# A change to a kernel

A Trainium2 kernel in raw Bass. Each change is traced through the code before it is run; then its result is given, and at the end why.

## The inputs

From the reference program:

~~~python
D_MODEL = 1024
BATCH = 1
SEQ = 1024
DEPTH = 1
DEC_BATCH = 8
DEC_SEQ = 4
PAST_LEN = 256
PAGE_SIZE = 128
SSM_WIDTH = D_MODEL // 2
SSM_GROUP_CH = 16
N_SSM_GROUPS = SSM_WIDTH // SSM_GROUP_CH
SSM_STATE = 64
HEAD_DIM = 64
HEADS_PER_GROUP = D_MODEL // 256
WINDOWS = (128, 512, 2048)
DILATIONS = (1, 4, 16)
N_ATTN_GROUPS = len(WINDOWS)
ATTN_QKV_WIDTH = N_ATTN_GROUPS * HEADS_PER_GROUP * HEAD_DIM
ATTN_OUT_WIDTH = HEADS_PER_GROUP * HEAD_DIM
IN_PROJ_WIDTH = SSM_WIDTH + 3 * ATTN_QKV_WIDTH
N_EXPERT_GROUPS = 4
EXPERTS_PER_GROUP = 8
N_EXPERTS = N_EXPERT_GROUPS * EXPERTS_PER_GROUP
TOP_K_IN_GROUP = 2
EXPERT_FF = D_MODEL // 4
RMS_EPS = 1e-6
NEG_INF = -1e30
kernel_name = "hybrid_s5_dilated_attn_hmoe_step"
~~~

The reference program's inputs, by name, type and shape:

~~~text
x_prompt: float32 [1, 1024, 1024]
x_sample: float32 [8, 4, 1024]
cache_k_w128: float32 [1, 8, 128, 4, 64]
cache_v_w128: float32 [1, 8, 128, 4, 64]
cache_k_w512: float32 [1, 8, 256, 4, 64]
cache_v_w512: float32 [1, 8, 256, 4, 64]
cache_k_w2048: float32 [1, 8, 256, 4, 64]
cache_v_w2048: float32 [1, 8, 256, 4, 64]
state_ssm_re: float32 [1, 8, 32, 64]
state_ssm_im: float32 [1, 8, 32, 64]
c_prompt: float32 [1, 1024]
c_sample: float32 [8, 1024]
w_ada: float32 [1, 1024, 6144]
b_ada: float32 [1, 6144]
g_norm_mix: float32 [1, 1024]
g_norm_ffn: float32 [1, 1024]
g_final: float32 [1024]
w_in: float32 [1, 1024, 2816]
ssm_a_re: float32 [1, 32, 64]
ssm_a_im: float32 [1, 32, 64]
ssm_b_re: float32 [1, 32, 64, 16]
ssm_b_im: float32 [1, 32, 64, 16]
ssm_c_re: float32 [1, 32, 16, 64]
ssm_c_im: float32 [1, 32, 16, 64]
ssm_log_step: float32 [1, 32]
ssm_d: float32 [1, 512]
w_glu: float32 [1, 512, 512]
w_br_ssm: float32 [1, 512, 1024]
w_br_attn: float32 [1, 256, 1024]
w_mgate: float32 [1, 1024, 2048]
b_mgate: float32 [1, 2048]
w_out: float32 [1, 1024, 1024]
w_router_grp: float32 [1, 1024, 4]
b_router_grp: float32 [1, 4]
w_router_exp: float32 [1, 1024, 32]
b_router_exp: float32 [1, 32]
w_exp_gate: float32 [1, 32, 1024, 256]
w_exp_up: float32 [1, 32, 1024, 256]
w_exp_down: float32 [1, 32, 256, 1024]
~~~

## The kernel

This version passes the check below. Parts that the changes do not touch are left out, as marked.

~~~python
import math
from contextlib import ExitStack
import numpy as np
import concourse.bass as bass
from concourse import mybir
ALU = mybir.AluOpType
ACT = mybir.ActivationFunctionType
AX = mybir.AxisListType
F32 = mybir.dt.float32
I32 = mybir.dt.int32
U32 = mybir.dt.uint32
P = 128
D = 1024
KT = D // P
SEQ = 1024
DEC_B, DEC_T = 8, 4
NS = DEC_B * DEC_T
N = SEQ + NS
TT = SEQ // P
NT = TT + 1
# ... lines 21 to 23 left out
GROUPS = 3
# ... lines 25 to 31 left out
NE, NG, EPG, FF = 32, 4, 8, 256
# ... lines 33 to 46 left out
WB = 256
# ... lines 48 to 51 left out
        self.sem, self.n = sem, 0
    def step(self, eng, ins):
        self.n += 1
        ins.then_inc(self.sem, 1)
        eng.wait_ge(self.sem, self.n)
def build(nc, I, O, scratch):
    ctx = ExitStack()
    with ctx:
        def sb(name, shape, dt=F32, stack=ctx):
            return stack.enter_context(nc.sbuf_tensor(name, shape, dt))
        front_sems = []
        def sem(name):
            if front_sems is not None:
                s = nc.alloc_semaphore(name)
                front_sems.append(s)
                return s
            return ctx.enter_context(nc.semaphore(name))
        ident = sb("ident", [P, P])
        band_mask = sb("band_mask", [P, 2 * P])
        pair_mask = sb("pair_mask", [P, P])
# ... lines 72 to 77 left out
        v_mem = sb("v_new", [P, 3 * WB])
# ... lines 79 to 82 left out
        big = sb("big", [P, 19584])
# ... lines 84 to 87 left out
        psum = ctx.enter_context(nc.psum_tensor("psum", [P, 8, 512], F32))
# ... lines 89 to 161 left out
        with ExitStack() as st:
# ... lines 163 to 212 left out
            with nc.Block() as block:
                @block.sync
                def _(sp):
# ... lines 216 to 218 left out
                    sp.dma_start(xr[0:NS, TT, :], I["x_sample"].rearrange("b t d -> (b t) d")).then_inc(s_xrow[1], 16)
                    for n, blk in enumerate(order):
                        if n >= RING:
# ... lines 222 to 224 left out
                            elif old in QK:
                                sp.wait_ge(s_pr, nth[QK.index(old), "P3"])
# ... lines 227 to 274 left out
                def _(pe):
# ... lines 276 to 281 left out
                    nc.tensor.transpose(bank[0][:, 256:336], p_rows[:, :], ident[0:80, 0:80]).then_inc(s_ct, 1)
# ... lines 283 to 425 left out
                    for n in range(order.index(("v", 0)), len(order)):
# ... lines 427 to 432 left out
                        if kind == "v":
                            for t in range(NT):
# ... lines 435 to 437 left out
                                if e in v_unit:
                                    pe.wait_ge(s_vt, v_unit.index(e) + 1)
# ... lines 440 to 470 left out
                def _(act):
# ... lines 472 to 481 left out
                    for part, tiles in enumerate((range(4), range(4, NT))):
# ... lines 483 to 487 left out
                        act.sem_inc(s_ssq, 1)
# ... lines 489 to 532 left out
                def _(dve):
# ... lines 534 to 543 left out
                    def copy_ada(b):
# ... lines 545 to 559 left out
                        if b % 4 == 3:
                            dve.sem_inc(s_vready, 1)
# ... lines 562 to 641 left out
                    dve.sem_inc(s_modv, 1)
# ... lines 643 to 655 left out
                    def modulate_samples():
# ... lines 657 to 659 left out
                        V.tensor_tensor(h_s, h_s, mod_t[:, 0:8, 1:9].unsqueeze(3).to_broadcast(per_seq), ALU.add).then_inc(s_hmd, 1)
# ... lines 661 to 752 left out
        with ExitStack() as st:
# ... lines 754 to 760 left out
            with nc.Block() as block:
# ... lines 762 to 788 left out
                def _(pe):
# ... lines 790 to 817 left out
                    def u_step(i):
# ... lines 819 to 832 left out
                        pe.wait_ge(s_uc, TT + half)
# ... lines 834 to 881 left out
                def _(dve):
                    V = nc.vector
                    for i in range(NU + 1):
                        if i < NU:
# ... lines 886 to 898 left out
                            V.tensor_reduce(o_sb[:, i % OB, :, HD].rearrange("p (k r) -> p r k", r=2),
                                            s_sb[:, i % 2, :, 0:w], AX.X, ALU.max, negate=True).then_inc(s_nm, 1)
                        if i < U_STEPS:
                            t, half = i // 2, i % 2
                            if t == TT:
                                dve.wait_ge(s_uu, TT + half + 1)
# ... lines 905 to 965 left out
                def _(sp):
# ... lines 967 to 972 left out
                    for u, (g, t) in enumerate(att):
# ... lines 974 to 977 left out
                        if u == 2 * TT:
                            sp.wait_ge(s_uu, TT)
# ... lines 980 to 1025 left out
        s_kc, s_vc = [sem(f"cache_k{g}_loaded") for g in range(GROUPS)], [sem(f"cache_v{g}_loaded") for g in range(GROUPS)]
# ... lines 1027 to 1051 left out
        with ExitStack() as st:
# ... lines 1053 to 1079 left out
            with nc.Block() as block:
# ... lines 1081 to 1143 left out
                def _(pe):
# ... lines 1145 to 1159 left out
                    T_.transpose(bank[3][:, 0:48], par_rows[:, :], ident[0:48, 0:48]).then_inc(s_pt4, 1)
# ... lines 1161 to 1170 left out
                    for g in range(GROUPS):
# ... lines 1172 to 1200 left out
                        nc.tensor.transpose(bank[1][0:NS, 256:256 + P], p2[:, DK[g]:DK[g] + NS], ident[:, :]).then_inc(s_ptp, 1)
                        fill(f"values{g}")
                        pe.wait_ge(s_pte, g + 1)
                        pe.wait_ge(s_vc[g], 16 * (KB[g] if g < 2 else 16))
# ... lines 1205 to 1228 left out
                def _(dve):
# ... lines 1230 to 1241 left out
                    V.tensor_copy(par_rows[32:48, :].rearrange("p (r s) -> p r s", r=2),
                                  ls[32:48, :].unsqueeze(2).to_broadcast([16, 2, SSM_S])).then_inc(s_dtr, 1)
# ... lines 1244 to 1250 left out
                    dve.sem_inc(s_a3, 1)
# ... lines 1252 to 1260 left out
                    dve.sem_inc(s_a3, 1)
# ... lines 1262 to 1266 left out
                    dve.sem_inc(s_cah, 1)
                    co, si, mag = sm[:, 7, :], sm[:, 8, :], sm[:, 5, :]
                    def powers():
# ... lines 1270 to 1283 left out
                        dve.sem_inc(s_pw, 1)
# ... lines 1285 to 1310 left out
                    bb_re, bb_im = (bb[:, i].unsqueeze(2).to_broadcast(sh4) for i in range(2))
# ... lines 1312 to 1332 left out
                    def e_table(stop):
# ... lines 1334 to 1339 left out
                        while e_width[0] < min(stop, NCH):
# ... lines 1341 to 1343 left out
                            cmul(e_re[:, :, w_:2 * w_], e_im[:, :, w_:2 * w_], e_re[:, :, 0:w_], e_im[:, :, 0:w_],
                                 turn_of[0][0].unsqueeze(2).to_broadcast(sh), turn_of[0][1].unsqueeze(2).to_broadcast(sh), t_)
# ... lines 1346 to 1349 left out
                    for g in range(GROUPS):
# ... lines 1351 to 1364 left out
                        V.tensor_reduce(d_sb[:, HD:HD + 1], s2[:, 0:wd], AX.X, ALU.max, negate=True).then_inc(s_nx, 1)
# ... lines 1366 to 1376 left out
                    V.memset(merge[1][:, TT - 5].rearrange("p g h d -> p (g h d)"), 1.0).then_inc(s_clr, 1)
# ... lines 1378 to 1380 left out
                    for m_, (_, t0, t1) in zip(merge, MERGE):
                        nm = m_[:, :, :, :, HD]
                        c.step(dve, V.tensor_reduce(lo[:, t0:t1, :], nm.rearrange("p t g h -> p t h g"), AX.X, ALU.min))
                        c.step(dve, V.tensor_tensor(small[0][:, t0:t1], nm, lo[:, t0:t1, :].unsqueeze(2).to_broadcast([P, t1 - t0, GROUPS, HEADS]),
                                                    ALU.subtract))
                    dve.sem_inc(s_dif, 1)
# ... lines 1387 to 1389 left out
                    c.step(dve, V.tensor_reduce(tm[:, :, :], small[0][:, :, :, :].rearrange("p t g h -> p t h g"), AX.X, ALU.add))
                    c.step(dve, V.reciprocal(tm[:, :, :], tm[:, :, :]))
                    c.step(dve, V.tensor_tensor(small[0][:, :, :, :], small[1][:, :, :, :],
                                                tm[:, :, :].unsqueeze(2).to_broadcast([P, NT, GROUPS, HEADS]), ALU.mult))
                    for m_, (_, t0, t1) in zip(merge, MERGE):
                        flat = m_.rearrange("p t g h d -> p (t g h) d")[:, :, 0:HD]
                        c.step(dve, V.tensor_tensor(flat, flat, small[0][:, t0:t1].rearrange("p t g h -> p (t g h)").unsqueeze(2)
# ... lines 1397 to 1400 left out
                    dve.sem_inc(s_mrg, 1)
# ... lines 1402 to 1474 left out
        s_lgt, s_lgc, s_lgst = (sem("late_gate_in_psum"), sem("late_gate_ready"), [sem(f"late_gate_stored{i}") for i in range(2)])
        with ExitStack() as st:
# ... lines 1477 to 1489 left out
            with nc.Block() as block:
# ... lines 1491 to 1534 left out
                def _(act):
                    A = nc.scalar
                    late_done = [0]
                    def late(n):
                        for i in range(late_done[0], late_done[0] + n):
# ... lines 1540 to 1543 left out
                            A.activation(g_late[:, i % 2, :], bank[LATE_BANK[i]][:, 0:CW], ACT.Identity, bias=prm_t[:, 64 + x:65 + x]).then_inc(s_lgc, 1)
                            act.wait_ge(s_lgc, i + 1)
# ... lines 1546 to 1595 left out
                def _(pe):
                    T_ = nc.tensor
                    late_done = [0]
                    def late(n):
                        for i in range(late_done[0], late_done[0] + n):
# ... lines 1601 to 1603 left out
                            if same:
                                pe.wait_ge(s_lgc, same[-1] + 1)
# ... lines 1606 to 1610 left out
                    for i in range(8):
                        if i >= 2:
                            pe.wait_ge(s_ue, i - 1)
                        for j in range(4):
                            m = T_.transpose(bank[i % 2][:, j * P:(j + 1) * P],
                                             u_rows[:, 4 * i + j, :, :].rearrange("p j c -> p (j c)"), ident[:, :])
                        m.then_inc(s_ut, 1)
                    def turn_u_samples():
                        pe.wait_ge(s_usl, 16 * 2 * DEC_T)
                        pe.wait_ge(s_ue, 7)
                        for g in range(SSM_G):
                            m = T_.transpose(bank[0][:, 16 * g:16 * g + 16], us[:, g, :, :].rearrange("p j c -> p (j c)"), ident[0:16, 0:16])
# ... lines 1623 to 1644 left out
                    def turn(n):
                        if n >= 2:
                            pe.wait_ge(s_we, n - 1)
                        for i, b_ in enumerate((ba_re, ba_im)):
                            m = T_.transpose(bank[4 + n % 2][:, i * P:(i + 1) * P], b_[:, n, :, :].rearrange("p j c -> p (j c)"), ident[:, :])
# ... lines 1650 to 1667 left out
                    def turn_y(ct):
                        pe.wait_ge(s_ye, ct + 1)
                        for x in (2 * ct, 2 * ct + 1):
                            if x >= 2:
                                pe.wait_ge(s_yte, x - 1)
                            for j in range(4):
                                m = T_.transpose(bank[6 + x % 2][:, j * P:(j + 1) * P],
                                                 y_rows[:, 4 * (x % 2) + j, 4 * ct:4 * ct + 4].rearrange("p n r c -> p (n r c)"), ident[:, :])
                            m.then_inc(s_yt, 1)
                    for q in range(4):
# ... lines 1678 to 1680 left out
                        if q == 1:
                            pe.wait_ge(s_lgc, 12 + SCAN_FILL)
# ... lines 1683 to 1716 left out
                    for ct in range(4):
                        for i in range(DEC_T):
                            m = T_.transpose(bank[2][:, (ct * DEC_T + i) * 8:(ct * DEC_T + i) * 8 + 8],
                                             ys[:, i, 4 * ct:4 * ct + 4].rearrange("p n r c -> p (n r c)"), ident[0:8, 0:8])
                    m.then_inc(s_yt, 1)
                    pe.wait_ge(s_fin, 1)
                    for i, v_ in enumerate((v_re, v_im)):
                        T_.transpose(bank[3][0:SP2, i * P:(i + 1) * P], v_[:, :, NCH], ident[:, :])
                    for i in range(2):
                        m = T_.transpose(bank[3][:, (2 + i) * P:(3 + i) * P], fs[:, i, :, :].rearrange("p b n -> p (b n)"), ident[:, :])
# ... lines 1727 to 1744 left out
                def _(dve):
# ... lines 1746 to 1762 left out
                    V.tensor_tensor(d_eye, d_row.rearrange("p (g c) -> p g c", g=SSM_G),
                                    ident[0:SSM_C, 0:SSM_C].unsqueeze(1).to_broadcast([SSM_C, SSM_G, SSM_C]), ALU.mult).then_inc(s_deye, 1)
# ... lines 1765 to 1769 left out
                    for q in range(4):
# ... lines 1771 to 1791 left out
                        dve.sem_inc(s_x, 1)
                    sh = [P, SP2, DEC_B]
                    a4r, a4i = (pw[:, i, DEC_T, :].unsqueeze(2).to_broadcast(sh) for i in range(2))
# ... lines 1795 to 1799 left out
                    dve.sem_inc(s_fin, 1)
# ... lines 1801 to 1828 left out
        x2 = h_t[:, 0:TT * D].rearrange("p (t d) -> p t d", t=TT)
        x2_s = big[0:NS, 6208:6208 + D]
        def x2_of(t):
            return x2[:, t, :] if t < TT else x2_s
# ... lines 1833 to 1894 left out
        row_bias = sb("router_bias", [P, NG + NE])
        limits = sb("expert_limits", [P, 3, NE])
        cap, first, over = (limits[:, i, :] for i in range(3))
        idx = sb("idx", [P, 1], I32)
# ... lines 1899 to 1909 stand in the diff
        ov_place = sb("overflow_place", [P, PAIRS, P])
        ov_block = sb("overflow_block", [P, PAIRS, 2, OVB])
        w_gu_sb = [sb(f"w_gate_up{i}", [P, KT * 2 * FF]) for i in range(2)]
        seq, tri, ones = band_mask[:, 0:P], band_mask[:, P:2 * P], pair_mask[:, :]
        w_r = dec_mask[1][:, :].rearrange("p (k e) -> p k e", k=KT)
# ... lines 1915 to 1925 left out
        l_gu, l_dn = w_gu[(NE - 1) % GSLOTS], w_dn[(NE - 1) % DSLOTS]
        lx, lx_t, ly, lsil, lhid, lhid_t = xg[1], x_t[1], y_e[1], sil[1], hid[1], hid_t[1]
# ... lines 1928 to 1941 left out
        logits = take(NT, NG + NE)
        gmax, gsum, vmin, l1, l2, e2, w1 = (take(W) for _ in range(7))
        eg, eq4, ohg = (take(W, NG) for _ in range(3))
        lsel, masked, eq8 = (take(W, EPG) for _ in range(3))
        oh = [take(W, EPG) for _ in range(2)]
        prod = take(W, NG, EPG)
        both, earlier = take(NT, NE), take(NT, NE)
        pos, full = take(W, NE), take(W, NE)
        picked = take(2, W, NE)
# ... lines 1951 to 1958 left out
        cnt, blocks, incl, start = (ovp[:, NE * i:NE * (i + 1)] for i in range(4))
# ... lines 1960 to 1962 left out
        ov_prod = ovp[:, 256:256 + NT * NE].rearrange("p (t e) -> p t e", t=NT)
        total = sb("members", [P, NE])
# ... lines 1965 to 1973 left out
        LAST = [(sum(CAP[:e + 1]) // CHUNK - 1) // 4 for e in range(NE - 1)]
# ... lines 1975 to 1977 left out
        s_ht5, s_hc5, s_lg, s_lgc = (sem("h2_t_in_psum"), sem("h2_t_copied"), sem("logits_in_psum"), sem("logits_ready"))
        s_h2s = [sem(f"h2_rows_stored{i}") for i in range(2)]
        s_io6, s_tri, s_shift, s_ex = sem("iotas_ready"), sem("triangle_ready"), sem("shifted_logits"), sem("exponentials")
# ... lines 1981 to 1993 left out
        s_lseen, s_lst = sem("loop_turn_seen"), sem("last_rows_stored")
# ... lines 1995 to 1999 left out
        s_lfl, s_rc8 = sem("loop_first_cleared"), sem("x3_root_inverted")
# ... lines 2001 to 2005 left out
        def load_gate_up(sp, e):
            i, _ = use_of(e, GSLOTS)
            for a, name in enumerate(("w_exp_gate", "w_exp_up")):
                sp.dma_start(w_gu[i][:, a].rearrange("p k f -> p (k f)"), I[name][0, e].rearrange("(p k) f -> p (k f)", p=P)).then_inc(s_wgu[i], 16)
        def load_down(sp, e):
# ... lines 2011 to 2018 stand in the diff
        s_add = sem("rows_added_by_vector")
# ... lines 2020 to 2026 stand in the diff
        def down_bank(b, f):
            return bank[4 + f] if b < ROUNDS - 1 else bank[(1, 7)[f]]
        PAIR = [psum[:, i:i + 2, :] for i in (0, 2, 6, 4)]
        sq8 = ring_all[:, 0:D]
# ... lines 2031 to 2036 stand in the diff
        with nc.Block() as block:
            @block.sync
            def _(sp):
# ... lines 2040 to 2042 left out
                for t in range(TT):
                    sp.dma_start(x2[:, t, :], I["x_prompt"][0, t * P:(t + 1) * P, :]).then_inc(s_xr5[min(t, 1)], 16)
                sp.dma_start(w_r[:, :, 0:NG], I["w_router_grp"][0].rearrange("(k p) e -> p k e", p=P)).then_inc(s_rt, 16)
                sp.dma_start(w_r[:, :, NG:NG + NE], I["w_router_exp"][0].rearrange("(k p) e -> p k e", p=P)).then_inc(s_rt, 16)
                sp.dma_start(x2_s, I["x_sample"].rearrange("b t d -> (b t) d")).then_inc(s_xs5, 16)
                sp.dma_start(row_bias[:, 0:NG], I["b_router_grp"].to_broadcast([P, NG])).then_inc(s_rb, 16)
                sp.dma_start(row_bias[:, NG:NG + NE], I["b_router_exp"].to_broadcast([P, NE])).then_inc(s_rb, 16)
                for i, v in enumerate(("gain2", "shift2")):
                    sp.dma_start(vec_cols[:, i, :], scratch["vector_p"][:, VEC_COL[v]:VEC_COL[v] + D].rearrange("o (k p) -> p (o k)", p=P),
                                 allow_slow_non_contiguous=True).then_inc(s_vc, 16)
                load_gate_up(sp, 0)
                load_down(sp, 0)
                sp.wait_ge(s_h2, 2)
                load_down(sp, 1)
# ... lines 2057 to 2073 stand in the diff
                        load_gate_up(sp, e + 1)
                    sp.wait_ge(s_dn, LAST[e - DSLOTS] + 1)
                    load_down(sp, e)
                sp.wait_ge(s_gup, LAST[NE - 1 - GSLOTS] + 1)
                sp.wait_ge(s_dn, LAST[NE - 1 - DSLOTS] + 1)
                turns = loop_turns(sp)
                with sp.Fori(0, turns) as n:
                    e = sp.value_load(blk_i[0:1, bass.ds(n, 1)], min_val=0, max_val=NE - 1)
# ... lines 2082 to 2087 left out
                    for t in ADD_ORDER:
                        for rows, s_rows, row0 in ((gr, s_fa, 0), (gs, s_fb, TOKENS)):
                            sp.dma_start(rows[t][0:rows_of(t), :], scratch["expert_rows"][row0 + t * P:row0 + t * P + rows_of(t), :]).then_inc(s_rows[t], 16)
                    sp.wait_ge(s_ldn, n + 1)
                    for a, t in enumerate(ADD_ORDER):
                        sp.wait_ge(s_y8, NT * n + a + 1)
                        dst = O["y_p"][0, t * P:(t + 1) * P, :] if t < TT else O["y_s"].rearrange("b t d -> (b t) d")
                        sp.dma_start(dst, gr[t][0:rows_of(t), :]).then_inc(s_os8, 16)
                    sp.wait_ge(s_os8, 16 * NT * n + 16 * NT)
                    sp.sem_inc(s_lseen, 1)
            @block.gpsimd
            def _(pool):
# ... lines 2100 to 2106 left out
                c.step(pool, G.memset(ones, 1.0))
                G.affine_select(out=tri, in_=tri, compare_op=ALU.is_gt, fill=0.0, base=0,
                                pattern=[[1, P]], channel_multiplier=-1).then_inc(s_tri, 1)
# ... lines 2110 to 2141 left out
                def loop_block(n, column):
# ... lines 2143 to 2147 left out
                    pool.sem_inc(s_lseen, 1)
# ... lines 2149 to 2152 left out
                    pool.sem_inc(s_lseen, 1)
# ... lines 2154 to 2159 left out
            def _(pe):
# ... lines 2161 to 2187 left out
                def turn_h2(i):
# ... lines 2189 to 2192 left out
                    for k in range(KT):
                        m = T_.transpose(bank[4 + k // 4][:, (k % 4) * P:(k % 4) * P + r], h2_row[i % 2][0:r, k * P:(k + 1) * P], ident[0:r, 0:r])
                    m.then_inc(s_ht5, 1)
                def route(i):
                    r = rows_of(TILES[i])
                    pe.wait_ge(s_hc5, i + 1)
                    if i == 0:
# ... lines 2200 to 2216 stand in the diff
                    for k in range(4 * f, 4 * f + 4):
                        m = T_.transpose(bank[4 + f][:, (k % 4) * P:(k % 4 + 1) * P], x2[:, TILES[NT - 1], k * P:(k + 1) * P], ident[:, :])
                    m.then_inc(s_ht5, 1)
                def route_last():
                    pe.wait_ge(s_wrs, 1)
                    pe.wait_ge(s_lgc, NT - 1)
# ... lines 2223 to 2237 left out
                def rank(g):
                    a, b = PARTS[g]
                    pe.wait_ge(s_cnt, g + 1)
                    if g == 0:
                        pe.wait_ge(s_tri, 1)
                    f = "p t e -> p (t e)"
                    T_.matmul(RANK[g], tri, both[:, a:b, :].rearrange(f), start=True, stop=False)
                    T_.matmul(RANK[g], ones, earlier[:, a:b, :].rearrange(f), start=False, stop=True).then_inc(s_rank, 1)
# ... lines 2246 to 2252 left out
                for i in range(NT):
# ... lines 2254 to 2265 left out
                        turn_h2(i - 1)
                    if i != 2:
                        out_block(i, 2)
# ... lines 2269 to 2275 stand in the diff
                    if i == 6:
                        rank(0)
                    if i == 7:
# ... lines 2279 to 2284 left out
                def turn_x(b):
# ... lines 2286 to 2289 left out
                    for k in range(KT):
                        m = T_.transpose(bank[2 + k // 4][:, (k % 4) * P:(k % 4 + 1) * P], xg[i][:, k:D:KT], ident[:, :])
# ... lines 2292 to 2310 left out
                def turn_hid(b):
# ... lines 2312 to 2314 left out
                    for k in range(2):
                        m = T_.transpose(bank[6][:, k * P:(k + 1) * P], hid[b % 2][:, k * P:(k + 1) * P], ident[:, :])
# ... lines 2317 to 2336 left out
                def members():
                    pe.wait_ge(s_map, 2)
                    T_.matmul(MEMBERS, ones, total[:, :], start=True, stop=True).then_inc(s_rank, 1)
# ... lines 2340 to 2353 left out
                def turn_loop_x(n):
                    pe.wait_ge(s_lxg, 16 * (n + 1))
                    for k in range(KT):
                        m = T_.transpose(bank[2 + k // 4][:, (k % 4) * P:(k % 4 + 1) * P], lx[:, k:D:KT], ident[:, :])
# ... lines 2358 to 2363 left out
                with pe.Fori(0, turns) as n:
# ... lines 2365 to 2370 left out
                    for k in range(2):
                        m = T_.transpose(bank[6][:, k * P:(k + 1) * P], lhid[:, k * P:(k + 1) * P], ident[:, :])
# ... lines 2373 to 2375 left out
                    pe.wait_ge(s_dna, ROUNDS)
                    pe.wait_ge(s_dnd, ROUNDS)
                    for f in range(2):
# ... lines 2379 to 2391 stand in the diff
                                pe.sem_inc(s_lseen, 1)
                                for f in range(2):
                                    m = T_.matmul(PAIR[a % 4][0:r, f, :], ident_first[0:r, 0:r], rows[t][0:r, 512 * f:512 * (f + 1)],
# ... lines 2395 to 2398 left out
                    pe.sem_inc(s_lseen, 1)
            @block.scalar
            def _(act):
# ... lines 2402 to 2409 left out
                def copy_h2(i):
                    r = rows_of(TILES[i])
                    act.wait_ge(s_ht5, i + 1)
# ... lines 2413 to 2416 left out
                def copy_last(f):
                    act.wait_ge(s_ht5, NT + f)
# ... lines 2419 to 2472 left out
                with act.Fori(0, turns) as n:
                    act.wait_ge(s_lgu, n + 1)
                    A.activation(lsil, bank[0][:, 0:FF], ACT.Silu).then_inc(s_lsil, 1)
                    act.sem_inc(s_lseen, 1)
                    A.activation(spare[:, 0:1], spare[:, 1:2], ACT.Sqrt)
                    for a, t in enumerate(ADD_ORDER):
# ... lines 2479 to 2487 left out
            def _(dve):
# ... lines 2489 to 2493 left out
                def red(out, in_, op):
                    c.step(dve, V.tensor_reduce(out, in_, AX.X, op))
# ... lines 2496 to 2504 left out
                for e in (NE - 2, NE - 1):
                    c.step(dve, V.memset(cap[:, e:e + 1], float(CAP[e])))
                c.step(dve, V.tensor_scalar(first, seq[:, 0:NE], float(FIRST[1]), None, ALU.mult))
# ... lines 2508 to 2511 left out
                dve.sem_inc(s_lhid, 1)
                def tile(i):
                    t = TILES[i]
                    r = rows_of(t)
                    rows_ = row_p if t < TT else row_s
# ... lines 2517 to 2521 left out
                    if i == 2:
                        dve.wait_ge(s_xr5[1], 16 * (TT - 1))
                    if t == TT:
                        dve.wait_ge(s_xs5, 16)
                    h2 = h2_row[i % 2][0:r, :]
                    if i >= 2:
                        dve.wait_ge(s_h2s[i % 2], 16 * (i // 2))
                        dve.wait_ge(s_ht5, i - 1)
                    if t == TT:
# ... lines 2531 to 2547 left out
                def last_half(f):
                    i, t, at = NT - 1, TILES[NT - 1], last_halves[f]
                    h2 = h2_row[i % 2]
                    if f == 0:
                        dve.wait_ge(s_h2s[i % 2], 16 * (i // 2))
                        dve.wait_ge(s_ht5, i - 1)
# ... lines 2554 to 2565 left out
                    dve.wait_ge(s_rt5, NT)
                    V.reciprocal(ss5[:, t:t + 1], ss5[:, t:t + 1]).then_inc(s_rc5, 1)
                def scale_router():
# ... lines 2569 to 2574 stand in the diff
                def take_last_logits():
                    t = TILES[NT - 1]
                    dve.wait_ge(s_lg, NT)
                    dve.wait_ge(s_rc5, 1)
                    dve.wait_ge(s_slc, 1)
                    V.scalar_tensor_tensor(out=logits[:, NT - 1, :], in0=LAST_LOGITS, scalar=ss5[:, t:t + 1], in1=shift_logits[:, :],
                                           op0=ALU.mult, op1=ALU.add).then_inc(s_lgc, 1)
                def take_logits(i):
# ... lines 2583 to 2586 left out
                    V.tensor_tensor(logits[0:r, i, :], bank[6][0:r, 0:NG + NE], row_bias[0:r, :], ALU.add).then_inc(s_lgc, 1)
                def choose(g):
                    a, b = PARTS[g]
                    n = b - a
                    dve.wait_ge(s_lgc, b)
# ... lines 2592 to 2594 left out
                    def wide(v, w):
                        return v[:, 0:n].unsqueeze(2).to_broadcast([P, n, w])
                    def first_of(out, values, best, eq, w):
                        tt(eq[:, 0:n], values, wide(best, w), ALU.is_equal)
                        c.step(dve, V.scalar_tensor_tensor(out=eq[:, 0:n], in0=eq[:, 0:n], scalar=-64.0,
                                                           in1=seq[:, 0:w].unsqueeze(1).to_broadcast([P, n, w]), op0=ALU.mult, op1=ALU.add))
                        red(vmin[:, 0:n], eq[:, 0:n], ALU.min)
                        tt(out[:, 0:n], eq[:, 0:n], wide(vmin, w), ALU.is_equal)
                    lg, le = logits[:, a:b, 0:NG], logits[:, a:b, NG:NG + NE]
                    by_group = [P, n, NG, EPG]
                    red(gmax[:, 0:n], lg, ALU.max)
                    first_of(ohg, lg, gmax, eq4, NG)
                    tt(prod[:, 0:n], le.rearrange("p t (g k) -> p t g k", g=NG), ohg[:, 0:n].unsqueeze(3).to_broadcast(by_group), ALU.mult)
# ... lines 2608 to 2613 left out
                    for k in range(2):
                        tt(mem[:, k, a:b, :].rearrange("p t (g k) -> p t g k", g=NG), ohg[:, 0:n].unsqueeze(3).to_broadcast(by_group),
                           oh[k][:, 0:n].unsqueeze(2).to_broadcast(by_group), ALU.mult)
                    if TT in TILES[a:b]:
                        x = TILES.index(TT)
# ... lines 2619 to 2623 left out
                    dve.sem_inc(s_cnt, 1)
                    tt(eg[:, 0:n], lg, wide(gmax, NG), ALU.subtract)
                    tt(e2[:, 0:n], l2[:, 0:n], l1[:, 0:n], ALU.subtract)
                    dve.sem_inc(s_shift, 1)
# ... lines 2628 to 2639 left out
                def select(g):
# ... lines 2641 to 2643 left out
                    ranks = RANK[g].rearrange("p (t e) -> p t e", e=NE)
                    by_expert = [P, n, NE]
                    tt(full[:, 0:n], ranks, cap.unsqueeze(1).to_broadcast(by_expert), ALU.is_ge)
                    tt(pos[:, 0:n], ranks, first.unsqueeze(1).to_broadcast(by_expert), ALU.add)
# ... lines 2648 to 2651 left out
                    if TT in TILES[a:b]:
                        x = TILES.index(TT)
# ... lines 2654 to 2661 left out
                    tt(at_place[:, 0:2 * n], seq.unsqueeze(1).to_broadcast(sh), place[:, 1, 0:2 * n].unsqueeze(2).to_broadcast(sh), ALU.is_equal)
                    sh = [P, 2 * n, ROUNDS]
                    tt(in_block[:, 0:2 * n, 1], seq[:, 0:ROUNDS].unsqueeze(1).to_broadcast(sh), place[:, 0, 0:2 * n].unsqueeze(2).to_broadcast(sh), ALU.is_equal)
                    for k in range(2):
                        half = in_block[:, k * n:(k + 1) * n]
                        tt(half[:, :, 0], half[:, :, 1], ids[k][:, a:b].unsqueeze(2).to_broadcast([P, n, ROUNDS]), ALU.mult)
                        if g < 2:
                            tt(half[:, :, 1], half[:, :, 1], w_top[:, k, a:b].unsqueeze(2).to_broadcast([P, n, ROUNDS]), ALU.mult)
                    dve.sem_inc(s_sel, 1)
                def weights_of_last():
                    a, b = PARTS[2]
                    n = b - a
                    for k in range(2):
                        half = in_block[:, k * n:(k + 1) * n, 1]
                        tt(half, half, w_top[:, k, a:b].unsqueeze(2).to_broadcast([P, n, ROUNDS]), ALU.mult)
                    dve.sem_inc(s_sel, 1)
                for i in range(NT):
# ... lines 2679 to 2682 left out
                        weigh(1)
                        select(1)
                        last_half(1)
# ... lines 2686 to 2693 stand in the diff
                        weigh(0)
                        select(0)
                    if i == 7:
# ... lines 2697 to 2710 left out
                slot_gate = v_mem[:, 0:512]
                of_prompt, of_sample = v_mem[:, 512:512 + ROUNDS], v_mem[:, 640:640 + ROUNDS]
# ... lines 2713 to 2716 left out
                def overflow_blocks():
# ... lines 2718 to 2723 left out
                    c.step(dve, V.tensor_scalar(blocks[:, NE - 1:NE], blocks[:, NE - 1:NE], 1.0, None, ALU.max))
                    c.step(dve, V.tensor_tensor_scan(incl, ones[:, 0:NE], blocks, 0.0, ALU.mult, ALU.add))
                    for q in range(0, OVB, 8):
                        n = min(8, OVB - q)
                        part = cmp_[:, 0:n * NE].rearrange("p (b e) -> p b e", e=NE)
                        tt(part, incl[0:1, :].unsqueeze(1).to_broadcast([1, n, NE]),
                           seq[0:1, q:q + n].unsqueeze(2).to_broadcast([1, n, NE]), ALU.is_le)
                        red(blk_f[:, q:q + n], part, ALU.add)
                    c.step(dve, V.tensor_scalar(blk_f[:, 0:OVB], blk_f[:, 0:OVB], float(NE - 1), None, ALU.min))
                    c.step(dve, V.tensor_copy(blk_f[:, OVB:OVB + 1], incl[0:1, NE - 1:NE]))
                    c.step(dve, V.tensor_copy(blk_i[:, :], blk_f))
                    dve.sem_inc(s_blk, 1)
                    tt(start, incl, blocks, ALU.subtract)
                    c.step(dve, V.scalar_tensor_tensor(out=start, in0=start, scalar=float(P), in1=over, op0=ALU.mult, op1=ALU.add))
                def overflow_slots():
                    for k in range(2):
                        tt(ov_prod, mem[:, k], start.unsqueeze(1).to_broadcast([P, NT, NE]), ALU.mult)
# ... lines 2741 to 2755 left out
                def overflow_batch(q):
# ... lines 2757 to 2760 left out
                    tt(ov_place[:, :, :], seq.unsqueeze(1).to_broadcast(sh), ov_at[:, 1, s].unsqueeze(2).to_broadcast(sh), ALU.is_equal)
                    sh = [P, PAIRS, OVB]
                    tt(ov_block[:, :, 1, :], seq[:, ROUNDS:NBLK].unsqueeze(1).to_broadcast(sh), ov_at[:, 0, s].unsqueeze(2).to_broadcast(sh), ALU.is_equal)
# ... lines 2764 to 2768 left out
                    dve.sem_inc(s_ovb, 1)
# ... lines 2770 to 2807 left out
                    if b == 6:
                        overflow_map()
                copy_down(ROUNDS - 1)
# ... lines 2811 to 2817 stand in the diff
                    V.tensor_scalar(loop_rel[:, :], tile_first[:, :], loop_tok[:, 0:1], None, ALU.add).then_inc(s_lprep, 1)
                    V.tensor_scalar(loop_is[:, 0:1], loop_tok[:, 0:1], float(SEQ), None, ALU.is_lt).then_inc(s_lprep, 1)
                    V.tensor_scalar(loop_is[:, 1:2], loop_tok[:, 0:1], float(SEQ), None, ALU.is_ge).then_inc(s_lprep, 1)
                    dve.wait_ge(s_lprep, 5 * n + 3)
                    V.tensor_tensor(loop_at, seq.unsqueeze(1).to_broadcast([P, NT, P]), loop_rel[:, :].unsqueeze(2).to_broadcast([P, NT, P]),
# ... lines 2823 to 2830 left out
                    def add_rows(t):
                        for i, (rows, s_rows) in enumerate(((gr, s_fa), (gs, s_fb))):
                            dve.wait_ge(s_rows[t], 16 * n + 16)
                            V.scalar_tensor_tensor(out=x2[:, t, :], in0=rows[t], scalar=loop_first[:, 0:1], in1=x2[:, t, :],
                                                   op0=ALU.mult, op1=ALU.add).then_inc(s_add, 1)
                            dve.wait_ge(s_add, 2 * len(BY_VECTOR) * n + 2 * BY_VECTOR.index(t) + i + 1)
                    add_rows(BY_VECTOR[0])
                    dve.wait_ge(s_ldn, n + 1)
                    V.tensor_tensor(ly.rearrange("p (f c) -> p f c", f=2), PAIR[3], loop_gate.rearrange("p (f c) -> p f c", f=2),
                                    ALU.mult).then_inc(s_ly, 1)
                    def add_loop(a):
                        t = ADD_ORDER[a]
                        r = rows_of(t)
                        rows, x3 = PAIR[a % 4][0:r], halves(x2_of(t)[0:r, :])
                        dve.wait_ge(s_lrp, NT * n + a + 1)
                        if t == TT:
# ... lines 2847 to 2849 left out
                        else:
                            V.tensor_tensor(x3, x3, rows, ALU.add).then_inc(s_lad, 1)
                            dve.wait_ge(s_lad, NT * n + a + 1)
# ... lines 2853 to 2860 stand in the diff
                            v = rows_of(u)
                            dve.wait_ge(s_rt8, NT * n + a)
                            V.reciprocal(ss8[0:v, u:u + 1], ss8[0:v, u:u + 1]).then_inc(s_rc8, 1)
                            if a == 1:
                                dve.wait_ge(s_gf, 16)
                            dve.wait_ge(s_rc8, NT * n + a)
                            V.scalar_tensor_tensor(out=gr[u][0:v, :], in0=x2_of(u)[0:v, :], scalar=ss8[0:v, u:u + 1], in1=g_row[0:v, :],
                                                   op0=ALU.mult, op1=ALU.mult).then_inc(s_y8, 1)
# ... lines 2869 to 2875 stand in the diff
        ("pk1", (1, 1, 512, HEADS, HD)), ("pv1", (1, 1, 512, HEADS, HD)),
        ("pk2", (1, 1, 1024, HEADS, HD)), ("pv2", (1, 1, 1024, HEADS, HD)),
        ("p_re", (1, 1, SSM_G, SSM_S)), ("p_im", (1, 1, SSM_G, SSM_S)),
# ... lines 2879 to 2901 left out
~~~

## The check

Each version is built for the chip and then run in the instruction-level simulator with its race detector on. The run must end, and the outputs must be finite and agree with the reference within bounds. A version can fail by a data race, a semaphore race, a deadlock, NaN or inf, wrong values, a read of memory that it has not written, or a refusal by the build. The simulator fills memory that was never written with NaN and refuses most reads of bytes that still belong to an earlier tile.

## Change 1, to the kernel above

~~~diff
--- before.py
+++ after.py
@@ -1899,11 +1899,13 @@
         lw, loop_tok = sb("loop_weight", [P, 1]), sb("loop_token", [P, 1])
         w_rs = v_mem[:, 0:KT * (NG + NE)].rearrange("p (k e) -> p k e", k=KT)
         vec_cols = v_mem[:, 320:320 + 2 * KT].rearrange("p (i k) -> p i k", i=2)
-        shift_logits = v_mem[:, 384:384 + NG + NE]
+        shift_logits, shift_part = v_mem[:, 336:336 + NG + NE], v_mem[:, 384:384 + NG + NE]
+        shift_prod = v_mem[:, 448:448 + KT * (NG + NE)].rearrange("p (k e) -> p k e", k=KT)
         x2_last_t = big[:, 11328:12352].rearrange("p (k n) -> p k n", k=KT)
         SHIFT_LOGITS, LAST_LOGITS = bank[6][:, 128:128 + NG + NE], bank[6][:, 192:192 + NG + NE]
         s_vc, s_wrs, s_slg, s_slc = (sem("vector_columns_loaded"), sem("router_scaled"), sem("shift_logits_in_psum"),
                                      sem("shift_logits_ready"))
+        s_shp = sem("shift_products_summed")
         s_rc5, s_lhg, s_lhr, s_lh2 = (sem("last_root_inverted"), sem("last_h2_gained"), sem("last_h2_normed"), sem("last_h2_ready"))
         ss_half, s_half5 = sb("ss_of_first_half", [P, 1]), sem("first_half_of_last_tile_in_psum")
         PAIRS = 6
@@ -2011,8 +2013,8 @@
             i, _ = use_of(e, DSLOTS)
             sp.dma_start(w_dn[i], I["w_exp_down"][0, e].rearrange("(k p) f -> p k f", p=P)).then_inc(s_wdn[i], 16)
         AHEAD = 3
-        ADD_ORDER = [0, TT, 1, 2, 3, 4, 5, 6, 7]
-        BY_VECTOR, BY_PRODUCT = (0, 1, 3, 5), (TT, 2, 4, 6, 7)
+        ADD_ORDER = [0, 1, TT, 2, 3, 4, 5, 6, 7]
+        BY_VECTOR, BY_PRODUCT = (0, 1, 3, 5), (2, 4, 6, 7)
         s_gf, s_mx, s_sq8, s_rt8, s_y8, s_os8 = (sem("g_final_loaded"), sem("x3_ready"), sem("x3_squares"), sem("x3_root"),
                                                  sem("y_ready"), sem("y_stored"))
         s_fa, s_fb = [sem(f"first_rows{t}_loaded") for t in range(NT)], [sem(f"second_rows{t}_loaded") for t in range(NT)]
@@ -2020,7 +2022,7 @@
         gr = ([ring_all[:, 4096 + 1024 * t:5120 + 1024 * t] for t in range(4)] + [big[:, 12864 + 1024 * t:13888 + 1024 * t] for t in range(4)]
               + [big[:, 0:1024]])
         gs = ([w_gu_sb[1][:, 1024 * t:1024 * (t + 1)] for t in range(4)] + [big[:, 4160 + 1024 * t:5184 + 1024 * t] for t in range(2)]
-              + [big[:, 7232 + 1024 * t:8256 + 1024 * t] for t in range(2)] + [big[:, 1024:2048]])
+              + [big[:, 7232 + 1024 * t:8256 + 1024 * t] for t in range(2)] + [gr[TT][NS:2 * NS, :]])
         loop_gate, loop_at = w_gu_sb[0][:, 0:D], w_gu_sb[0][:, D:D + NT * P].rearrange("p (t n) -> p t n", t=NT)
         tile_first, loop_rel, loop_is = (sb(name, [P, NT]) for name in ("first_of_tile", "loop_token_in_tile", "loop_is_prompt"))
         eps = sb("epsilon", [P, 1])
@@ -2031,6 +2033,7 @@
         ss8 = sb("ss8", [P, NT])
         loop_first = sb("loop_is_first_turn", [P, 1])
         ident_first = sb("identity_in_first_turn", [P, P])
+        ident_pair = sb("two_identities_in_first_turn", [2 * NS, NS])
         g_row = row_p["gate1"]
         def halves(x):
             return x.rearrange("p (f c) -> p f c", f=2)
@@ -2057,17 +2060,16 @@
                 sp.wait_ge(s_op5, NT)
                 load_gate_up(sp, 1)
                 load_gate_up(sp, 2)
+                load_gate_up(sp, 3)
                 sp.wait_ge(s_h2s[0], 16 * 5)
                 sp.wait_ge(s_h2s[1], 16 * 4)
-                sp.wait_ge(s_ht5, NT + 1)
-                load_down(sp, 2)
-                load_gate_up(sp, 3)
                 sp.wait_ge(s_lg, NT)
-                load_down(sp, 3)
                 sp.wait_ge(s_tp, len(PARTS) + 1)
                 sp.wait_ge(s_xg[0], 16)
                 sp.wait_ge(s_xg[1], 16)
+                load_down(sp, 2)
                 load_gate_up(sp, 4)
+                load_down(sp, 3)
                 for e in range(4, NE - 1):
                     if e + 1 < NE - 1:
                         sp.wait_ge(s_gup, LAST[e + 1 - GSLOTS] + 1)
@@ -2200,17 +2202,16 @@
                         pe.wait_ge(s_rt, 32)
                     if i >= 1:
                         pe.wait_ge(s_lgc, i)
-                    if i == 3:
+                    if i == 4:
                         pe.wait_ge(s_slc, 1)
                     for k in range(KT):
                         m = T_.matmul(bank[6][0:r, 0:NG + NE], h2_t[:, k, 0:r], w_r[:, k, :], start=(k == 0), stop=(k == KT - 1))
                     m.then_inc(s_lg, 1)
                 def shift_logits_product():
-                    pe.wait_ge(s_vc, 32)
-                    pe.wait_ge(s_lgc, 2)
-                    for k in range(KT):
-                        m = T_.matmul(SHIFT_LOGITS, vec_cols[:, 1, k:k + 1].to_broadcast([P, P]), w_r[:, k, :], start=(k == 0), stop=(k == KT - 1))
-                    m.then_inc(s_slg, 1)
+                    pe.wait_ge(s_tri, 1)
+                    pe.wait_ge(s_shp, 1)
+                    pe.wait_ge(s_lgc, 3)
+                    T_.matmul(SHIFT_LOGITS, ones, shift_part[:, :], start=True, stop=True).then_inc(s_slg, 1)
                 def turn_last(f):
                     pe.wait_ge(s_hc5, NT - 1)
                     pe.wait_ge(s_x2, NT + f)
@@ -2269,7 +2270,7 @@
                     out_block(i, 3)
                     if i == NT - 1:
                         turn_last(0)
-                    if i == 3:
+                    if i == 4:
                         shift_logits_product()
                     if i >= 2:
                         route(i - 1)
@@ -2379,13 +2380,19 @@
                         for k in range(2):
                             m = T_.matmul(bank[4 + f], turned(lhid_t)[:, k, :], l_dn[:, k, f * 512:(f + 1) * 512], start=(k == 0), stop=(k == 1))
                     m.then_inc(s_ldn, 1)
+                    out_s = PAIR[ADD_ORDER.index(TT) % 4]
+                    for s_rows in (s_fa, s_fb):
+                        pe.wait_ge(s_rows[TT], 16 * n + 16)
+                    pe.sem_inc(s_lseen, 1)
+                    for f in range(2):
+                        T_.matmul(out_s[0:NS, f, :], ident_pair[:, :], big[0:2 * NS, 512 * f:512 * (f + 1)], start=True, stop=False)
                     pe.wait_ge(s_ly, n + 1)
                     for a, t in enumerate(ADD_ORDER):
                         if a >= 4:
                             pe.wait_ge(s_lad, NT * n + a - 3)
                         r = rows_of(t)
                         for f in range(2):
-                            m = T_.matmul(PAIR[a % 4][0:r, f, :], loop_at[:, t, 0:r], ly[:, 512 * f:512 * (f + 1)], start=True, stop=t in BY_VECTOR)
+                            m = T_.matmul(PAIR[a % 4][0:r, f, :], loop_at[:, t, 0:r], ly[:, 512 * f:512 * (f + 1)], start=t != TT, stop=t not in BY_PRODUCT)
                         if t in BY_PRODUCT:
                             for rows, s_rows in ((gr, s_fa), (gs, s_fb)):
                                 pe.wait_ge(s_rows[t], 16 * n + 16)
@@ -2569,6 +2576,8 @@
                     dve.wait_ge(s_rt, 32)
                     dve.wait_ge(s_vc, 32)
                     V.tensor_tensor(w_rs[:, :, :], w_r, vec_cols[:, 0, :].unsqueeze(2).to_broadcast([P, KT, NG + NE]), ALU.mult).then_inc(s_wrs, 1)
+                    c.step(dve, V.tensor_tensor(shift_prod, w_r, vec_cols[:, 1, :].unsqueeze(2).to_broadcast([P, KT, NG + NE]), ALU.mult))
+                    V.tensor_reduce(shift_part[:, :], shift_prod.rearrange("p k e -> p e k"), AX.X, ALU.add).then_inc(s_shp, 1)
                 def take_shift_logits():
                     dve.wait_ge(s_slg, 1)
                     V.tensor_tensor(shift_logits[:, :], SHIFT_LOGITS, row_bias[:, :], ALU.add).then_inc(s_slc, 1)
@@ -2686,8 +2695,9 @@
                     if i >= 1:
                         take_logits(i - 1)
                     if i == 3:
+                        scale_router()
+                    if i == 4:
                         take_shift_logits()
-                        scale_router()
                     if i == 5:
                         choose(0)
                     if i == 6:
@@ -2811,7 +2821,8 @@
                 dve.wait_ge(s_yst[1], 16 * (ROUNDS // 2))
                 V.memset(loop_first[:, :], 1.0).then_inc(s_lfl, 1)
                 V.tensor_copy(ident_first[:, :], ident[:, :]).then_inc(s_lfl, 1)
-                dve.wait_ge(s_lfl, 2)
+                V.tensor_tensor(ident_pair[:, :], ident[0:2 * NS, 0:NS], ident[0:2 * NS, NS:2 * NS], ALU.add).then_inc(s_lfl, 1)
+                dve.wait_ge(s_lfl, 3)
                 turns = loop_turns(dve)
                 with dve.Fori(0, turns) as n:
                     dve.wait_ge(s_lix, 3 * n + 3)
@@ -2853,8 +2864,8 @@
                             dve.sem_inc(s_mx, 1)
                     for a in range(NT + 1):
                         if a < NT:
-                            if ADD_ORDER[a] in BY_VECTOR[1:]:
-                                add_rows(ADD_ORDER[a])
+                            if a + 1 < NT and ADD_ORDER[a + 1] in BY_VECTOR:
+                                add_rows(ADD_ORDER[a + 1])
                             add_loop(a)
                         if a >= 1:
                             u = ADD_ORDER[a - 1]
@@ -2869,7 +2880,8 @@
                     dve.wait_ge(s_y8, NT * n + NT)
                     V.memset(loop_first[:, :], 0.0).then_inc(s_lfl, 1)
                     V.memset(ident_first[:, :], 0.0).then_inc(s_lfl, 1)
-                    dve.wait_ge(s_lfl, 2 * n + 4)
+                    V.memset(ident_pair[:, :], 0.0).then_inc(s_lfl, 1)
+                    dve.wait_ge(s_lfl, 3 * n + 6)
                     dve.sem_inc(s_lseen, 1)
 _OUT = [("y_p", (1, SEQ, D)), ("y_s", (DEC_B, DEC_T, D)),
         ("pk0", (1, 1, 128, HEADS, HD)), ("pv0", (1, 1, 128, HEADS, HD)),
~~~

### Trace

1. Hunks, in order.
 - Names: `shift_logits` moves to `v_mem` columns 336:372. New are `shift_part` 384:420, `shift_prod` 448:736 and semaphore `s_shp`.
 - `ADD_ORDER` puts TT third. `BY_PRODUCT` loses TT.
 - `gs[TT]` becomes `gr[TT][NS:2*NS, :]`, which is `big[32:64, 0:1024]`.
 - New SBUF `ident_pair` [64, 32].
 - SP queue: `load_gate_up(sp, 3)` earlier, the `s_ht5` wait removed, downs 2 and 3 later.
 - PE: the shift product is one matmul with `ones`, at i == 4; `route(4)` waits `s_slc`.
 - PE loop: two matmuls through `ident_pair` into `out_s` before the `s_ly` wait; start/stop flags change.
 - DVE: `scale_router` makes the products; `take_shift_logits` moves to i == 4.
 - DVE loop: `s_lfl` counts in threes; `add_rows` runs one tile ahead.

2. Columns of `v_mem`, 768 wide. `w_rs` takes 0:288, `vec_cols` 320:336, then 336:372, 384:420 and 448:736. These are disjoint and inside 768. Later names on the same tensor are `slot_gate` 0:512, `of_prompt` from 512 and `of_sample` from 640, defined in DVE's code after the tile loop. `shift_prod` has its only reader in `scale_router` at i == 3. Any other early alias of 448:736 would be in left-out lines.

3. Arithmetic of the shift. `w_r[p, k, e]` is loaded by "(k p) e -> p k e" and `vec_cols[p, 1, k]` by "(k p)". The product reduced over k gives one partial sum per partition. `T_.matmul(SHIFT_LOGITS, ones, shift_part[:, :], ...)` then sums over partitions and gives every output row the total. The old eight matmuls gave the same. `c.step` orders the product before the reduce on DVE; the reduce raises `s_shp`, which PE awaits.

4. Is `ones` ready at i == 4 rather than at `rank(0)`? `c.step(pool, G.memset(ones, 1.0))` waits for the memset before `affine_select` raises `s_tri`. PE waits `s_tri`, so both are complete. Only pool lines 2100 to 2106, left out, precede the memset.

5. Bank 6 collisions. The product waits `s_lgc >= 3`, so logits 0, 1 and 2 have been read. At i == 4 PE then issues `route(3)`, which waits only `s_lgc >= 3`. Could it write bank 6 while DVE reads `SHIFT_LOGITS`? DVE at i == 4 calls `take_logits(3)` first, so route 3 has finished before `take_shift_logits` reads. `route(4)` at i == 5 waits `s_slc`. The Trainium skill's PSUM page says two engines on one bank and quadrant collide even at other columns; here they are ordered. `first_mm` clears bits only, and no group is open across the product. Closed.

6. Cycle check: the PE product at i == 4 needs `s_shp` from DVE at i == 3, after `take_logits(2)`, which needs `route(2)` from PE at i == 3. The chain runs backwards in time only. `route_last` waits `s_wrs`, now raised no later in order. No deadlock here.

7. SP loads. Downs 2 and 3 now follow `s_lg >= NT`, `s_tp` and the two gathers. The last logits need the last transposes through `route_last`, so the removed `s_ht5` wait is implied for them. Nothing SP awaits there is shown needing down 2. Gate-up 3 now waits only `s_op5 >= NT`. Does its slot overlap rows still read by the h2 stores or transposes? The definition of `w_gu` is in lines 1915 to 1925, left out. This stays open, with no printed overlap. The order in which slots fill is unchanged.

8. Pair arithmetic. `ident[0:64, 0:32] + ident[0:64, 32:64]` gives row p a one at column p % 32. The matmul over `big[0:64]` therefore sums `gr[TT]` row j and `gs[TT]` row j. Both 32-row halves are written by the DMAs, whose counts `s_fa[TT]` and `s_fb[TT]` PE awaits at 16n + 16. K = 64 and output [32, 512] are legal, one bank each. Both inputs of the DVE add start at partition 0.

9. Banks of `out_s`. `ADD_ORDER.index(TT)` is 2, so `PAIR[2]` is banks 6 and 7. Bank 6 held the transposed `lhid`; the down matmuls read its copy `lhid_t`, so that copy is finished. Bank 7 on turn 0 was a `down_bank`, drained by the PE waits on `s_dna` and `s_dnd` at ROUNDS. On turn n+1 the last reader is DVE's add at a = 6 of turn n. `lhid` multiplies SiLU by a PSUM value, work open to DVE, since GpSimd cannot touch PSUM and ACT takes no second tensor. DVE makes it after finishing turn n, and PE transposes it before `out_s`. Ordered. DVE's `ly` reads banks 4 and 5, so it does not meet this write.

10. Accumulation. The `ident_pair` matmul has start=True; a = 0 and a = 1 use banks 0 to 3; at a = 2 the `loop_at` matmul has start=False and stop=True, adding onto set bits. At a = 6 the same banks restart after `s_lad >= 9n + 3`, raised in `add_loop(2)` by the instruction that reads them. Correct.

11. Does early `ident_pair` reading race with the memset, since it precedes the `s_ly` wait? The start value and each clear are waited by DVE (`s_lfl` 3, then 3n + 6: 6, 9, 12) before the next turn's `lhid`, which PE needs. The clear follows DVE's `s_lrp` wait for TT, hence the read. The constants agree: 3 initial plus 3 per turn. Other waits on `s_lfl` are not printed.

12. Overwrite of `gr[TT]`. `out=gr[u][0:v, :]` for TT comes at a = 3, after `add_loop(2)` waited `s_lrp`; matmuls complete in program order, so `big[0:64]` has been read. The next turn's load into rows 32:64 follows `s_os8` of all nine stores. On turn 0, rows 32:64 of columns 0:1024 are newly written; the columns were already the target of rows 0:32, and any tenant of rows 32:64 alone is not printed.

13. `add_rows` order. Before the loop 0; at a = 0, tile 1; at a = 3, tile 3; at a = 5, tile 5. That matches `BY_VECTOR.index`, so `s_add` targets 8n + 1 to 8n + 8 rise in order. Each row add precedes its tile's `add_loop`. The row loads are issued before SP's `s_ldn` wait, so PE's earlier wait closes no cycle.

14. `s_lseen` from PE: the product part falls from ten increments to nine per turn. No wait on `s_lseen` is printed, so no count is contradicted.

15. Weighing: every printed path closes. The riskiest new access is the early accumulation into banks 6 and 7 with `ident_pair`, closed by the waits on `s_dna`/`s_dnd` and by the `lhid` chain. What remains is gate-up 3's unseen slot. A pass is expected.

Verdict before the run: it passes the check (chance of passing: 75 in 100).

### Result

The version passed the check. It also gave the right result on a Trainium2 chip.

## Why change 1 passed

A near version failed with a data race:

~~~text
RaceCondition: Single-core race (core 0)
READ(pair_mask) without proper synchronization with prior op WRITE(pair_mask) which is Pool instruction #99, but this READ is only synchronized with Pool instructions through #97.
Prior Instruction I-6771 :  PL Memset wait:S[pool_chain6]>=1 out=[dt.float32@pair_mask_set:[[128, 128], [1, 128]]] mode=Const constant=1065353216  update:S[pool_chain6]++1
[cut]
~~~

From that version to this one:

~~~diff
--- before.py
+++ after.py
@@ -2209,4 +2209,5 @@
                     m.then_inc(s_lg, 1)
                 def shift_logits_product():
+                    pe.wait_ge(s_tri, 1)
                     pe.wait_ge(s_shp, 1)
                     pe.wait_ge(s_lgc, 3)
~~~

The easiest place to break is the new first reader of `ones`. `ones` is `pair_mask[:, :]`, set by Pool in `c.step(pool, G.memset(ones, 1.0))`. In the kernel before the change, the first printed matmul that reads `ones` is in `rank(0)`, at i == 6, behind `if g == 0: pe.wait_ge(s_tri, 1)`. The change puts an earlier reader at i == 4: `T_.matmul(SHIFT_LOGITS, ones, shift_part[:, :], ...)`. The wait in `rank` comes too late for it.

The added `pe.wait_ge(s_tri, 1)` in `shift_logits_product` closes this. `c.step` makes Pool wait for the memset before it issues the `affine_select` that raises `s_tri`, so the count implies that `ones` is written.

The near version differs by that line alone. Its message names a write of `pair_mask` by Pool instruction #99, a Memset of 1065353216 (1.0 in fp32), and a read synchronised only through #97. The reader's instruction is cut off, but the one added wait stands in front of the shift product, the only printed matmul on `ones` ahead of the wait in `rank`. `s_shp` and `s_lgc` are both raised by DVE, and by the message the read was ordered after Pool only through #97, so neither remaining wait covered the memset. The rule comes from the message and the code: a read of what another engine writes, with no barrier between, needs a wait that covers the write.

The trace in hindsight. The forecast was right. Step 4 decided it, by the memset, `c.step` and `s_tri`; step 15 nevertheless ranked the `ident_pair` accumulation as riskiest.

Step 5, "waits only `s_lgc >= 3`": `route(3)` also waits `s_hc5` at 4. Step 7, "now waits only `s_op5 >= NT`": the SP queue has already waited `s_h2` at 2. Step 7, "The order in which slots fill is unchanged": gate-up 3 now precedes down 2 and gate-up 4 precedes down 3; only the order within each ring stays. None of these changes the conclusion.

Steps 2, 7, 9, 12 and 14 leaned on left-out lines or inference. The pass settles, for the checked run, the open doubts over the gate-up 3 slot and the earlier tenants of `big[32:64, 0:1024]`.

To carry over. When a change adds an earlier reader of a constant that another engine writes, check that its engine has waited, at or before the new reader, on a count that implies that the write is complete; a wait at the old, later first reader does not cover it.
